# A change to a kernel

A Trainium2 kernel in raw Bass. Each change is traced through the code before it is run; then its result is given, and at the end why.

## The inputs

From the reference program:

~~~python
D_MODEL = 1024
BATCH = 1
SEQ = 512
DEPTH = 1
PLE_DIM = 256
MIX_WIDTH = D_MODEL
ATTN_WIDTH = MIX_WIDTH // 2
SGU_WIDTH = MIX_WIDTH - ATTN_WIDTH
HEAD_DIM = 64
N_ATTN_HEADS = ATTN_WIDTH // HEAD_DIM
N_SGU_GROUPS = 4
SGU_GROUP_DIM = SGU_WIDTH // N_SGU_GROUPS
SGU_CHUNK = 128
DILATION_PAIRS = ((128, 1), (512, 4), (2048, 16))
QBLK = 128
D_FF = ((8 * D_MODEL + 3 * 256 - 1) // (3 * 256)) * 256
PROJ_COLS = 3 * ATTN_WIDTH + 2 * SGU_WIDTH
EPS = 1e-6
NEG = -1e30
DEPTH_2 = 2
N_MIXERS = 2
N_A_LAYERS = (DEPTH_2 + 1) // 2
N_B_LAYERS = DEPTH_2 // 2
Q_BLOCK = 128
SB_HEADS = 16
SB_HEAD_DIM = D_MODEL // SB_HEADS
DSA_HEADS = 16
DSA_LATENT = 128
DSA_V_DIM = D_MODEL // DSA_HEADS
IDX_HEADS = 8
IDX_DIM = 64
TOPK_MAX = 256
DSA_IN = DSA_HEADS * DSA_LATENT + DSA_LATENT + IDX_HEADS * IDX_DIM + IDX_DIM + IDX_HEADS
NUM_BUCKETS = 32
MAX_DISTANCE = 128
FFN_DIM = 2816
CONV_W = 3
RMS_EPS = 1e-6
NEG_2 = -1e30
_drawn_inputs = setup_inputs
def setup_inputs(seed=0):
    out = dict(first_inputs(seed))
    for name, value in second_inputs(seed + 1).items():
        if name != "x":
            out[name + "_2"] = value
    return out
def setup_inputs(seed=0):
    import zlib
    import numpy as np
    out = dict(_drawn_inputs(seed))
    spreads = {}
    factors = {'sgu_ln_g': 3.478,
     'sgu_ln_b': 6.822,
     'b_pe_gate': 8.0,
     'ada_b_2': 6.372,
     'norm_mix_2': 6.356,
     'norm_ffn_2': 4.896,
     'dsa_q_norm_2': 8.0,
     'dsa_k_norm_2': 8.0,
     'rel_bias_2': 5.067,
     'ffn_conv_b_2': 8.0}
    for name, (base, spread) in spreads.items():
        noise = np.random.default_rng([zlib.crc32(name.encode()), seed]).standard_normal(out[name].shape)
        drawn = base * np.exp(spread * noise) if base else spread * noise
        out[name] = __import__('jax').numpy.asarray(drawn.astype(out[name].dtype))
    for name, factor in factors.items():
        out[name] = (out[name] * factor).astype(out[name].dtype)
    return out
~~~

## The kernel

This version passes the check below. Parts that the changes do not touch are left out, as marked.

~~~python
from contextlib import ExitStack
import math
import numpy as np
import concourse.bass as bass
from concourse import mybir
F32 = mybir.dt.float32
F32R = mybir.dt.float32r
BF16 = mybir.dt.bfloat16
U32 = mybir.dt.uint32
ACT = mybir.ActivationFunctionType
ALU = mybir.AluOpType
P = 128
S = 512
D = 1024
DC = D // P
TT = S // P
ATT = 512
A_HEADS, A_HD = 8, 64
GROUPS = 4
FF = 2816
FC = FF // P
PLE = 256
B_HEADS, B_HD = 16, 64
D_HEADS, D_LAT, D_V = 16, 128, 64
IDX_HEADS, IDX_DIM = 8, 64
TOPK = 128
BUCKETS, MAX_DIST = 32, 128
EPS = 1e-6
NEG = -1e30
TAKEN = -3e38
BLOCK = D
RAW = 4
SPLIT = 2
X_PARTS = 4
MOD = 6 * DC
SPAN = 640
ADA_STEP = 8
PHASES = [("z", 4), ("u", 4), ("q", 4), ("k", 4), ("v", 4), ("out1", 8), ("gu1", 2 * FC), ("down1", FC),
          ("pe_proj", 2), ("pe_gate", 8),
          ("bq", 8), ("bk", 8), ("bv", 8), ("out2", 8), ("gu2", 2 * FC), ("down2", FC),
          ("qi", 4), ("ki", 1), ("lat", 1), ("dq", 16), ("uv", 1), ("out3", 8), ("gu3", 2 * FC), ("down3", FC)]
START, _n = {}, 0
for _name, _count in PHASES:
    START[_name] = _n
    _n += _count
N_BLOCKS = _n
COUNT = dict(PHASES)
TILES = [("z", "act", 4), ("u", "act", 4), ("q", "act", 4), ("k", "act", 4), ("v", "act", 4), ("out1", "act", 8),
         ("gu1", "dve", 44), ("pe_proj", "act", 8), ("pe_gate", "act", 8), ("bq", "act", 8), ("bk", "act", 8),
         ("bv", "act", 8), ("out2", "x", 8), ("gu2", "dve", 44), ("qi", "act", 4), ("ki", "act", 1),
         ("lat", "act", 1), ("dq", "act", 16), ("uv", "act", 8), ("out3", "x", 8), ("gu3", "dve", 44)]
FREED, _t = {}, {"act": 0, "dve": 0, "x": 0}
for _name, _eng, _count in TILES:
    FREED[_name] = (_eng, dict(_t))
    _t[_eng] += _count
FREED["end"] = ("act", dict(_t))
SPLITS = [("pre_mix", 8), ("sgu", 4), ("attn", 4), ("pre_ffn", 8), ("down1", FC), ("p", 2), ("pe_gate", 8), ("mix0", 8),
          ("battn", 8), ("ffn0", 8), ("down2", FC), ("mix1", 8), ("dattn", 8), ("ffn1", 8), ("down3", FC)]
SPLIT_AT, _n = {}, 0
for _name, _count in SPLITS:
    SPLIT_AT[_name] = _n
    _n += _count
POOL_LOWS = ["pre_mix", "pre_ffn", "mix0", "ffn0", "mix1", "ffn1"]
POOL_AT = {name: DC // 2 * n for n, name in enumerate(POOL_LOWS)}
LOW_AT, _n = {}, 0
for _name, _count in SPLITS:
    LOW_AT[_name] = _n
    _n += _count // 2 if _name in POOL_LOWS else _count
NORM_GROUPS = {"pre_mix": (8,), "sgu": (4,), "attn": (3, 1), "post_mix": (7, 1), "pre_ffn": (4, 3, 1),
               "post_ffn": (2, 2, 2, 1, 1), "mix0": (7, 1), "ffn0": (7, 1), "mix1": (2, 2, 2, 1, 1), "ffn1": (7, 1)}
NORM_INDEX = {name: n for n, name in enumerate(NORM_GROUPS)}
NORM_CHUNKS = {name: sum(groups) for name, groups in NORM_GROUPS.items()}
SQUARE_AT, GROUP_AT, ADDED_AT, _k, _g = {}, {}, {}, 0, 0
for _name, _groups in NORM_GROUPS.items():
    SQUARE_AT[_name], GROUP_AT[_name], ADDED_AT[_name] = _k, _g, _k - _g
    _k, _g = _k + sum(_groups), _g + len(_groups)
def square_place(name, c):
    before = 0
    for g, size in enumerate(NORM_GROUPS[name]):
        if c < before + size:
            return g, c - before, ADDED_AT[name] + c - g - 1
        before += size
X_AT = {"post_mix": 0, "post_ffn": 8, "pe_gate": 16, "out2": 24, "down2": 32, "out3": 40, "down3": 48}
T_AT = {"pre_mix": 0, "sgu": 8, "attn": 12, "pre_ffn": 16, "mix0": 24, "ffn0": 32, "mix1": 40, "ffn1": 48}
VECS = [("ln_pre_mix", 8), ("attn_out_norm", 4), ("sgu_out_norm", 4), ("ln_post_mix", 8), ("ln_pre_ffn", 8),
# ... lines 86 to 91 left out
N_VECS = _n
CONSTS = ["ident", "ones", "neg_ones", "neg_suffix", "upper", "causal", "strict"]
def two_blocks(nc, x_in, p_in, vecs_in, stream_in, ada_in, consts_in, bias_in, onehot_in, rel_in, wi_in,
               sgu_g_in, sgu_b_in, bs_in, ws_in, c_in, scratch, out):
    ctx = ExitStack()
    def sb(name, shape, dt=F32, stack=None):
        return (stack or ctx).enter_context(nc.sbuf_tensor(name, shape, dt))
    def sem(name):
        return ctx.enter_context(nc.semaphore(name))
    with ctx:
# ... lines 102 to 153 left out
        bank = [ctx.enter_context(nc.psum_tensor(f"bank{i}", [P, S], F32)) for i in range(8)]
# ... lines 155 to 163 left out
        def vec(name, c, n=1):
            return vecs[:, VEC[name] + c:VEC[name] + c + n]
        def mod(layer, which, c):
            return mods[:, layer * MOD + which * DC + c:layer * MOD + which * DC + c + 1]
        def f32(ap):
            return ap.bitcast(F32)
# ... lines 170 to 203 left out
        def freed(name, n):
            eng, before = FREED[name]
            if eng == "x":
                return x_ready, X_AT[name] + n
            return banks_free[eng], 4 + before[eng] + n
        def low_done(name, c):
            if name not in POOL_LOWS:
                return lo_ready, LOW_AT[name] + c + 1
            return (lo_pool_ready, POOL_AT[name] + c // 2 + 1) if c % 2 else (lo_ready, LOW_AT[name] + c // 2 + 1)
        def pe_begin(pe, name):
            before = FREED[name][1]
            pe.wait_ge(banks_free["act"], 4 + before["act"])
            pe.wait_ge(banks_free["dve"], 4 + before["dve"])
        def pe_three_passes(pe, o, lhs_hi, lhs_lo, rhs_hi, rhs_lo, start, stop, **kw):
            pe.matmul(o, lhs_hi, rhs_hi, start=start, stop=False, **kw)
            pe.matmul(o, lhs_hi, rhs_lo, start=False, stop=False, **kw)
            return pe.matmul(o, lhs_lo, rhs_hi, start=False, stop=stop, **kw)
        def pe_tile(pe, name, j, i, split=None, first_bank=0):
            s = (START[name] + j) % SPLIT
            pe.wait_ge(split_ready, START[name] + 1 + i)
            counter, value = freed(name, i - 3)
            pe.wait_ge(counter, value)
            order = (4, 5, 6, 7, 0, 1, 2, 3) if name == "out1" else range(DC)
            for n, k in enumerate(order):
                if split == "attn":
                    pe.wait_ge(*low_done("sgu" if n < 4 else "attn", n % 4))
                elif split is not None:
                    pe.wait_ge(*low_done(split, n))
                m = pe_three_passes(pe, bank[(j + first_bank) % 4][:], w_hi[:, s, k * P:(k + 1) * P], w_lo[:, s, k * P:(k + 1) * P],
                                    a_hi[:, k, :], a_lo[:, k, :], n == 0, n == DC - 1)
            m.then_inc(block_done, 1)
        def pe_tiles(pe, name, split=None):
            n = COUNT[name]
            pe_begin(pe, name)
            if split is not None:
                for j in range(4):
                    pe_tile(pe, name, j, j, split if j == 0 else None)
            done = 4 if split is not None else 0
            if (n - done) // 4 > 1:
                with pe.Fori(done // 4, n // 4) as r:
                    for j in range(4):
                        pe_tile(pe, name, j, r * 4 + j)
                done = n // 4 * 4
            for i in range(done, n):
                pe_tile(pe, name, i % 4, i)
        def pe_token_tiles(pe, name, halves=1):
            pe_begin(pe, name)
            for h in range(halves):
                for b in range(4):
                    i = 4 * h + b
                    s = (START[name] + i) % SPLIT
                    pe.wait_ge(split_ready, START[name] + i + 1)
                    for t in range(TT):
                        if h and b == 0:
                            pe.wait_ge(*freed(name, t + 1))
                        for k2 in range(2):
                            k = 2 * b + k2
                            hi, lo = w_hi[:, s, k2 * S:(k2 + 1) * S], w_lo[:, s, k2 * S:(k2 + 1) * S]
                            xh, xl = a_hi[:, k, t * P:(t + 1) * P], a_lo[:, k, t * P:(t + 1) * P]
                            if name == "z" and t == 0:
                                pe.wait_ge(*low_done("pre_mix", k))
                            m = pe_three_passes(pe, bank[t][:], xh, xl, hi, lo, k == 0, k == DC - 1)
                    m.then_inc(block_done, 1)
        def sum_columns(name):
            return (bank[0] if name in ("post_ffn", "mix1") else bank[4])[:, 0:TT]
        def pe_sum_group(pe, name, g):
            size, before = NORM_GROUPS[name][g], sum(NORM_GROUPS[name][:g])
            if size > 1:
                pe.wait_ge(sq_added, ADDED_AT[name] + before + size - g - 1)
            else:
                pe.wait_ge(sq_ready, SQUARE_AT[name] + before + 1)
            for t in range(TT):
                m = pe.matmul(sum_columns(name)[:, t:t + 1], square_sum[:, (GROUP_AT[name] + g) % 2, t * P:(t + 1) * P], ones[:, 0:1],
                              start=g == t == 0, stop=g == len(NORM_GROUPS[name]) - 1, skip_group_check=True)
            m.then_inc(group_used, 1)
        def pe_spread(pe, name):
            pe.wait_ge(diag_ready, NORM_INDEX[name] + 1)
            pe.matmul(rstd_bank[:], ones, diag[:].rearrange("p t i -> p (t i)"), start=True, stop=True).then_inc(rstd_ready, 1)
        def pe_norm(pe, name, first=0):
            for g in range(first, len(NORM_GROUPS[name])):
                pe_sum_group(pe, name, g)
            pe_spread(pe, name)
        def pe_down(pe, name, n, norm=None):
            def chunk(j, i, start=False, stop=False):
                hi, lo = (first_hi, first_lo) if start else (a_hi[:, j, :], a_lo[:, j, :])
                s = (START[name] + j) % SPLIT
                pe.wait_ge(split_ready, START[name] + 1 + i)
                pe.wait_ge(lo_ready, LOW_AT[name] + 1 + i)
                for c in (4, 5, 6, 7, 0, 1, 2, 3) if start else range(DC):
                    if start and c == 0:
                        pe_begin(pe, {"down1": "pe_proj", "down2": "qi", "down3": "end"}[name])
                    m = pe_three_passes(pe, bank[c][:], w_hi[:, s, c * P:(c + 1) * P], w_lo[:, s, c * P:(c + 1) * P],
                                        hi, lo, start, stop, skip_group_check=True)
                    if stop and c < DC - 1:
                        m.then_inc(down_done, 1)
                    elif c == (3 if start else DC - 1):
                        m.then_inc(block_done, 1)
                    if stop and norm and c in (5, 7):
                        pe_sum_group(pe, norm, c // 2 - 2)
            for j in range(4):
                chunk(j, j, start=j == 0)
            with pe.Fori(1, FC // 4) as r:
                for j in range(4):
                    chunk(j, r * 4 + j)
            for i in range(FC // 4 * 4, FC):
                chunk(i % 4, i, stop=i == FC - 1)
        def attention(name, heads):
            sems = {k: sem(f"{name}_{k}") for k in
                    ("scores", "scaled", "masked", "exp", "rden", "normed", "turned", "copied", "out", "evac")}
            units = [(h, i) for h in range(heads) for i in range(TT)]
            return sems, units
# ... lines 315 to 317 left out
        def out_bank(h):
            return bank[6 + (h // 2) % 2]
# ... lines 320 to 407 left out
        B_PLACE = [(0, 0), (1, 0), (2, 0), (1, 384)]
        B_COLS = [S, S, 256]
        B_ORDER = (1, 2, 0)
        B_TILES = {1: (1, 3), 2: (2,), 0: (0,)}
# ... lines 412 to 415 left out
        def b_bank(h, n):
            return bank[((0, 1, 2), (3, 5, 6))[h % 2][n]]
        def b_slice(flat, slots, h, n, cols=None, at=0):
            o = (h % slots) * 1280 + n * S + at
            return flat[:, o:o + (B_COLS[n] if cols is None else cols)]
        def soft_buf(h, n):
            return b_slice(y_flat, 3, h, n)
        def sp_high(h, n, cols=None, at=0):
            return b_slice(hi_flat, 2, h, n, cols, at)
        def sp_low(h, n, cols=None, at=0):
            return b_slice(lo_flat, 2, h, n, cols, at)
        def weight_buf(h, n, cols=None, at=0):
            return b_slice(bias_flat, 3, h, n, cols, at)
        def b_values(h, j):
            return (tmp, probs_t)[h // 8][:, j, P * (h % 8 // 2):P * (h % 8 // 2) + P]
        def pe_stick(pe):
            for step in range(B_HEADS + 2):
                if step < B_HEADS:
                    h = step
                    for n in B_ORDER:
                        if h >= 2:
                            pe.wait_ge(b_a, 3 * (h - 2) + B_ORDER.index(n) + 1)
                        for j in B_TILES[n]:
                            at = B_PLACE[j][1]
                            w = S - P * j
                            pe.matmul(b_bank(h, n)[:, at:at + w], big[:, 16 + h // 2, j * P:(j + 1) * P],
                                      big[:, h, j * P:S], start=j != 3, stop=True, skip_group_check=True)
                            m = pe.matmul(b_bank(h, n)[:, at:at + P], ident_b[:], strict_b[:], start=False, stop=True,
                                          skip_group_check=True)
                        m.then_inc(b_z, 1)
                if 1 <= step <= B_HEADS:
                    h = step - 1
                    for n in B_ORDER:
                        pe.wait_ge(b_lo, 3 * h + (3 if n == 0 else 2))
                        for j in B_TILES[n]:
                            at = B_PLACE[j][1]
                            for j2 in range(j, TT):
                                n2, at2 = B_PLACE[j2]
                                w = S - P * j2
                                for part in (sp_high, sp_low):
                                    m = pe.matmul(b_bank(h, n)[:, at + P * (j2 - j):at + P * (j2 - j) + w],
                                                  (neg_suffix_r if j2 == j else neg_ones_r)[:], part(h, n2, w, at2),
                                                  start=False, stop=True, skip_group_check=True)
                        m.then_inc(b_e, 1)
                if step >= 2:
                    h = step - 2
                    pe.wait_ge(b_a, 3 * (h + 1))
                    if h >= 2:
                        pe.wait_ge(b_evac, h - 1)
                    o = bank[(4, 7)[h % 2]]
                    for j in range(TT):
                        n, at = B_PLACE[j]
                        w = S - P * j
                        m = pe.matmul(o[:, P * j:S], b_values(h, j), weight_buf(h, n, w, at), start=j == 0, stop=j == TT - 1)
                    m.then_inc(b_out, 1)
# ... lines 471 to 486 left out
        def dve_low_of_bank(v, name, c, b):
            v.wait_ge(hi_ready, SPLIT_AT[name] + c + 1)
            v.tensor_tensor(a_lo[:, c, :], b[:], f32(a_hi[:, c, :]), ALU.subtract).then_inc(lo_ready, 1)
# ... lines 490 to 511 left out
        def act_squares(a, name, srcs, waits):
            for c, src in enumerate(srcs):
                a.wait_ge(*waits(c))
                act_square(a, name, c, src)
        def act_square(a, name, c, src):
            g, place, added = square_place(name, c)
            g += GROUP_AT[name]
            if place == 0:
                if g >= 2:
                    a.wait_ge(group_used, g - 1)
                dst = square_sum[:, g % 2, :]
            else:
                if added >= 2:
                    a.wait_ge(sq_added, added - 1)
                dst = squares[:, added % 2, :]
            a.activation(dst, src, ACT.Square).then_inc(sq_ready, 1)
        def inverse_index(name):
            return NORM_INDEX[name] + 2 * (name == "ffn1")
        def act_rms(a, name):
            a.wait_ge(inverse_step, 5 * inverse_index(name) + 1)
            a.activation(rms[:, 0, :], rms[:, 1, :], ACT.Sqrt).then_inc(rms_ready, 1)
        def dve_inverse(v, steps, sums, width, rms_done, n):
            mean, r, a, b = (steps[:, k, :] for k in range(1, 5))
            v.tensor_scalar(mean, sums, 1.0 / width, EPS, ALU.mult, ALU.add).then_inc(inverse_step, 1)
            v.wait_ge(*rms_done)
            v.reciprocal(r, steps[:, 0, :]).then_inc(inverse_step, 1)
            v.wait_ge(inverse_step, 5 * n + 2)
            v.scalar_tensor_tensor(a, r, -0.5, mean, ALU.mult, ALU.mult).then_inc(inverse_step, 1)
            v.wait_ge(inverse_step, 5 * n + 3)
            v.tensor_tensor(b, a, r, ALU.mult).then_inc(inverse_step, 1)
            v.wait_ge(inverse_step, 5 * n + 4)
            v.scalar_tensor_tensor(mean, b, 1.5, r, ALU.add, ALU.mult).then_inc(inverse_step, 1)
            v.wait_ge(inverse_step, 5 * n + 5)
        def dve_diag(v, name, add=True):
            s = NORM_INDEX[name]
            if add:
                dve_add_squares(v, name)
            v.wait_ge(group_used, GROUP_AT[name] + len(NORM_GROUPS[name]))
            dve_inverse(v, rms, sum_columns(name), P * NORM_CHUNKS[name], (rms_ready, s + 1), inverse_index(name))
            dve_write_diag(v).then_inc(diag_ready, 1)
            v.wait_ge(rstd_ready, s + 1)
        def dve_add_square(v, name, c):
            g, place, added = square_place(name, c)
            if place:
                v.wait_ge(sq_ready, SQUARE_AT[name] + c + 1)
                if place > 1:
                    v.wait_ge(sq_added, added)
                group = square_sum[:, (GROUP_AT[name] + g) % 2, :]
                v.tensor_tensor(group, group, squares[:, added % 2, :], ALU.add).then_inc(sq_added, 1)
        def dve_add_squares(v, name):
            for c in range(NORM_CHUNKS[name]):
                dve_add_square(v, name, c)
        def dve_write_diag(v):
            return v.tensor_tensor(diag[:], ident.unsqueeze(1).broadcast_to([P, TT, P]),
                                   rms[:, 1, :].unsqueeze(2).broadcast_to([P, TT, P]), ALU.mult)
        def write_low(e, sem_done, split, c, shift=None, first=0):
            e.wait_ge(hi_ready, SPLIT_AT[split] + c + 1)
            hi, lo = f32(a_hi[:, first + c, :]), a_lo[:, first + c, :]
            if shift is None:
                e.tensor_tensor(lo, tmp[:, c % 4, :], hi, ALU.subtract).then_inc(sem_done, 1)
            else:
                e.scalar_tensor_tensor(lo, tmp[:, c % 4, :], shift(c), hi, ALU.add, ALU.subtract).then_inc(sem_done, 1)
        def dve_scale_split(v, name, split, chunks, srcs, gain, shift=None, first=0):
            shared = split in POOL_LOWS
            for c in range(chunks + 1):
                if c < chunks:
                    if shared and c in (5, 7):
                        v.wait_ge(*low_done(split, c - 4))
                    v.scalar_tensor_tensor(tmp[:, c % 4, :], srcs(c), gain(c), rstd_bank[:], ALU.mult, ALU.mult).then_inc(scaled_ready, 1)
                if c >= 1 and not (shared and (c - 1) % 2):
                    write_low(v, lo_ready, split, c - 1, shift, first)
        def act_high(a, name, chunks, shift=None, first=0):
            for c in range(chunks):
                a.wait_ge(scaled_ready, T_AT[name] + c + 1)
                if shift is None:
                    a.activation(a_hi[:, first + c, :], tmp[:, c % 4, :], ACT.Copy).then_inc(hi_ready, 1)
                elif c % 2 == 0:
                    a.activation(a_hi[:, first + c, :], tmp[:, c % 4, :], ACT.Identity, bias=shift(c)).then_inc(hi_ready, 1)
                else:
                    a.activation(a_hi[:, first + c, :], tmp[:, c % 4, :], ACT.Identity, bias=shift(c))
                    a.activation(tmp[:, c % 4, :], tmp[:, c % 4, :], ACT.Identity, bias=shift(c)).then_inc(hi_ready, 1)
        first_hi, first_lo = lat_hi[:], lat_lo[:]
        def act_split_first_hidden(a, name):
            if name == "down1":
                a.wait_ge(*freed("gu1", 2))
            else:
                a.wait_ge(hidden_ready, 2 + FC * (name == "down3") + 1)
            a.activation(first_hi, big[:, 0, :], ACT.Copy).then_inc(hi_ready, 1)
        def dve_split_first_hidden(v, name):
            v.wait_ge(hi_ready, SPLIT_AT[name] + 1)
            v.tensor_tensor(first_lo, big[:, 0, :], f32(first_hi), ALU.subtract).then_inc(lo_ready, 1)
        def act_split_hidden(a, name):
            for t in range(1, FC):
                if t == 1:
                    a.wait_ge(block_done, START[name])
                if t >= 5:
                    a.wait_ge(block_done, START[name] + t - 3)
                if name == "down1":
                    a.wait_ge(*freed("gu1", 2 * t + 2))
                else:
                    a.wait_ge(hidden_ready, 2 + FC * (name == "down3") + t + 1)
                a.activation(a_hi[:, t % 4, :], big[:, t, :], ACT.Copy).then_inc(hi_ready, 1)
        def dve_split_hidden(v, name):
            for t in range(1, FC):
                v.wait_ge(hi_ready, SPLIT_AT[name] + t + 1)
                v.tensor_tensor(a_lo[:, t % 4, :], big[:, t, :], f32(a_hi[:, t % 4, :]), ALU.subtract).then_inc(lo_ready, 1)
        def wait_down(e, n, c):
            if c < DC - 1:
                e.wait_ge(down_done, (DC - 1) * n + c + 1)
            else:
                e.wait_ge(block_done, START[("down1", "down2", "down3")[n]] + FC)
# ... lines 623 to 631 left out
            def load(j, b):
                sp.wait_ge(split_ready, b - (RAW - 1))
                sp.dma_start(raw[:, j, :], stream_in[bass.ds(b, 1)].rearrange("o p n -> (o p) n")).then_inc(raw_landed[j], 16)
# ... lines 635 to 644 left out
        def _(pool):
            def split(j, s, b, turn, wait=True):
                pool.wait_ge(raw_landed[j], turn * 16 + 16)
                if wait:
                    pool.wait_ge(block_done, b - (SPLIT - 1))
                pool.sem_inc(split_begun, 1)
                pool.tensor_scalar(w_hi[:, s, :], raw[:, j, :], 1.0, 1.0, ALU.mult, ALU.mult).then_inc(high_ready, 1)
                pool.wait_ge(high_ready, b + 1)
                pool.tensor_tensor(w_lo[:, s, :], raw[:, j, :], f32(w_hi[:, s, :]), ALU.subtract).then_inc(split_ready, 1)
            def pool_lows(name):
                for c in range(1, DC, 2):
                    write_low(pool, lo_pool_ready, name, c)
            def split_stream(first, end):
                turns = (end - first) // RAW
                with pool.Fori(0, turns) as r:
                    for j in range(first, first + RAW):
                        split(j % RAW, j % SPLIT, r * RAW + j, r + j // RAW)
                for b in range(first + turns * RAW, end):
                    split(b % RAW, b % SPLIT, b, b // RAW)
# ... lines 664 to 667 left out
            for b in range(SPLIT):
                split(b, b, b, 0, wait=False)
            pool_lows("pre_mix")
            split_stream(SPLIT, START["gu1"] + SPLIT)
# ... lines 672 to 679 left out
            pool_lows("mix0")
            split_stream(START["bq"] + SPLIT, START["out2"] + SPLIT)
            for h in range(B_HEADS):
                for n in (1, 2, 0):
                    pool.wait_ge(b_hi, 3 * h + (1, 2, 0).index(n) + 1)
                    if h >= 2 and n == 1:
                        pool.wait_ge(b_e, 3 * (h - 1))
                    pool.tensor_tensor(sp_low(h, n), soft_buf(h, n), f32(sp_high(h, n)), ALU.subtract).then_inc(b_lo, 1)
            split_stream(START["out2"] + SPLIT, START["gu2"] + SPLIT)
            pool_lows("ffn0")
            split_stream(START["gu2"] + SPLIT, START["qi"] + SPLIT)
            pool_lows("mix1")
            split_stream(START["qi"] + SPLIT, START["gu3"] + SPLIT)
            pool_lows("ffn1")
            split_stream(START["gu3"] + SPLIT, N_BLOCKS)
        @block.tensor
        def _(pe):
            pe.wait_ge(masks_ready, 4)
            pe_norm(pe, "pre_mix")
            pe.wait_ge(onehot_landed, 32)
            big_flat = big[:].rearrange("p c s -> p (c s)")
# ... lines 701 to 704 left out
            pe_token_tiles(pe, "z")
            pe_tiles(pe, "u")
            pe_tiles(pe, "q")
            pe.wait_ge(z_normed, 2 * 16 + TT)
            pe.wait_ge(ws_masked, 1)
            for g in range(GROUPS):
# ... lines 711 to 713 left out
                    m = pe.matmul(bank[5 + g % 3][:, i * P:(i + 1) * P], big[:, 16 + i, g * P:(g + 1) * P], ws[:, g, :],
                                  start=True, stop=True)
                m.then_inc(mixed_ready, 1)
            pe_tiles(pe, "k")
            pe_token_tiles(pe, "v")
            pe_norm(pe, "sgu")
            pe.wait_ge(*freed("v", 4))
            pe.wait_ge(mixed_step, 4)
            pe.wait_ge(zeroed, 2)
            pe_attention(pe, a_sems, a_units,
                         lambda h, i: big[:, h, i * P:(i + 1) * P],
                         lambda h, cols: big[:, 16 + h // 2, 0:cols],
                         lambda h, j: big[:, 8 + j, h * A_HD:(h + 1) * A_HD],
                         lambda u: y[:, u % 4, :], None, lambda c: (a_sems["evac"], c + 1))
            pe_norm(pe, "attn")
            pe_tiles(pe, "out1", "attn")
            pe_norm(pe, "post_mix")
            pe_norm(pe, "pre_ffn")
            pe_tiles(pe, "gu1", "pre_ffn")
            pe_down(pe, "down1", 0, norm="post_ffn")
            for g in range(2, 5):
                pe_sum_group(pe, "post_ffn", g)
            pe.wait_ge(down_taken, 8)
            pe.wait_ge(inverse_step, 5 * NORM_INDEX["post_ffn"] + 1)
            pe_begin(pe, "pe_proj")
            pe.wait_ge(*low_done("p", 1))
            for b in range(2):
                s = (START["pe_proj"] + b) % SPLIT
                pe.wait_ge(split_ready, START["pe_proj"] + b + 1)
                for t in range(4):
                    pe.wait_ge(*freed("pe_proj", 4 * b + t - 3))
                    for k in range(2):
                        o = (2 * t + k) * P
                        m = pe_three_passes(pe, bank[t][:], w_hi[:, s, o:o + P], w_lo[:, s, o:o + P],
                                            a_hi[:, 4 + k, :], a_lo[:, 4 + k, :], k == 0, k == 1)
                    m.then_inc(*((pe_ready, 1) if t < 3 else (block_done, 1)))
                    if b == 0 and t == 1:
                        pe_spread(pe, "post_ffn")
            pe_tiles(pe, "pe_gate", "pe_gate")
            pe_norm(pe, "mix0")
            pe_tiles(pe, "bq", "mix0")
            pe_tiles(pe, "bk")
            pe_token_tiles(pe, "bv", 2)
            pe.wait_ge(*freed("bv", 8))
            pe.wait_ge(zeroed, 4)
            pe_stick(pe)
            pe_tiles(pe, "out2", "battn")
            pe_norm(pe, "ffn0")
            pe_tiles(pe, "gu2", "ffn0")
            pe_down(pe, "down2", 1, norm="mix1")
            pe_norm(pe, "mix1", 2)
            pe_tiles(pe, "qi", "mix1")
            pe_tiles(pe, "ki")
            pe.wait_ge(wi_split, 2)
            for t in range(TT):
                for k in range(DC):
                    m = pe_three_passes(pe, bank[7][:, t * 8:(t + 1) * 8], a_hi[:, k, t * P:(t + 1) * P],
                                        a_lo[:, k, t * P:(t + 1) * P], wi_hi[:, k, :], wi_lo[:, k, :], k == 0, k == DC - 1)
            m.then_inc(wi_ready, 1)
            def index_scores(n):
                i, h = 1 + n // IDX_HEADS, n % IDX_HEADS
                cols = P * (i + 1)
                if n == 0:
                    pe.wait_ge(*freed("ki", 1))
                    pe.wait_ge(index_init, 8)
                if n >= 2:
                    pe.wait_ge(relu_ready, n - 1)
                pe.matmul(bank[(4, 6)[n % 2]][:, 0:cols], big[:, 16 + h // 2, i * P:(i + 1) * P], tmp[:, 2 + h % 2, 0:cols],
                          start=True, stop=True).then_inc(index_ready, 1)
            def head_sum(m):
                pe.wait_ge(qsq_ready, m + 1)
                for t in range(TT):
                    p = pe.matmul(head_sums[:, m * TT + t:m * TT + t + 1], tmp[:, m % 2, t * P:(t + 1) * P], ones[:, 0:1],
                                  start=t == 0, stop=True, skip_group_check=True)
                p.then_inc(qsum_ready, 1)
            pe_begin(pe, "lat")
            pe_tile(pe, "lat", 0, 0)
            for i in range(D_HEADS):
                pe_tile(pe, "dq", i % 4, i, first_bank=1)
                if i == 1:
                    pe.wait_ge(k_diag_ready, 1)
# ... lines 795 to 807 left out
                                        w_hi[:, s, h * S:(h + 1) * S], w_lo[:, s, h * S:(h + 1) * S], True, True)
                    if h == 0 or t < 3:
                        m.then_inc(uv_ready, 1)
            m.then_inc(block_done, 1)
            pe.wait_ge(*freed("uv", 8))
            pe.wait_ge(selected, 4)
            pe.wait_ge(k_scaled, 1)
            pe.wait_ge(inverse_step, 5 * 10 + 1)
            pe_attention(pe, d_sems, d_units,
                         lambda h, i: big[:, h, i * P:(i + 1) * P],
                         lambda h, cols: k_lat[:, 0:cols],
                         lambda h, j: big[:, 16 + 2 * j + h // 8, 64 * (h % 8):64 * (h % 8) + 64],
                         lambda u: probs_t[:, u % 4, :],
                         lambda i, cols: not_selected[:, i, 0:cols],
                         lambda c: low_done("dattn", c), read="scaled")
            pe_tiles(pe, "out3", "dattn")
            pe_norm(pe, "ffn1")
            pe_tiles(pe, "gu3", "ffn1")
            pe_down(pe, "down3", 2)
        def act_tile(a, name, n, b, dst, func=ACT.Copy, **kw):
            a.wait_ge(block_done, b + 1)
            a.activation(dst, bank[n % 4][:], func, **kw).then_inc(banks_free["act"], 1)
        def act_query_pair(a, name, c, scale):
            a.wait_ge(block_done, START[name] + c + 1)
            for half in range(2):
                rows = slice(64 * half, 64 * half + 64)
                m = a.activation(big[rows, 2 * c + half, :], bank[c % 4][rows, :], ACT.Copy, scale=scale)
            m.then_inc(banks_free["act"], 1)
        def ada_load(a, n, m):
            a.dma_start(y_flat[:, m * D:(m + 1) * D], ada_in[bass.ds(n, 1)].rearrange("o p k -> (o p) k")).then_inc(ada_landed[m], 16)
        def act_conv(a, layer):
            phase = "gu2" if layer == 0 else "gu3"
            a.preload_act_table(ACT.Silu)
            def turn(r, split=False):
                for jj in range(2):
                    a.wait_ge(hidden_ready, layer * FC + jj + 1 + 2 * r)
                    for g in range(2):
                        n = 2 * jj + g
                        col = VEC["conv"] + (layer * FC + jj) * 8 + 4 * g
                        a.wait_ge(block_done, START[phase] + n + 1 + 4 * r)
                        a.activation(tmp[:, n, :], bank[n][:], ACT.Identity, bias=vecs[:, bass.ds(r * 16 + (col + 3), 1)],
                                     scale=vecs[:, bass.ds(r * 16 + (col + 2), 1)]).then_inc(conv_base, 1)
                    counter, value = freed(phase, 2 * jj + 1)
                    a.wait_ge(counter, value + 4 * r)
                    a.activation(tmp[:, 2 * jj, :], tmp[:, 2 * jj, :], ACT.Silu).then_inc(silu_ready, 1)
                    if split and jj == 0:
                        act_split_first_hidden(a, "down2" if layer == 0 else "down3")
            with a.Fori(0, FC // 2 - 1) as r:
                turn(r)
            turn(FC // 2 - 1, split=True)
        def act_x_square(a, name, update, c):
            a.wait_ge(x_ready, X_AT[update] + c + 1)
            act_square(a, name, c, x[:, c, :])
        def act_x_squares(a, name, update):
            act_squares(a, name, [x[:, c, :] for c in range(DC)], lambda c: (x_ready, X_AT[update] + c + 1))
        def act_stream_squares(a, name, n, tile_ready, done):
            for c in range(DC):
                tile_ready(c)
                b = bank[c % n][:]
                act_square(a, name, c, b)
                a.activation(y[:, c, :], b, ACT.Copy).then_inc(done, 1)
        @block.scalar
        def _(a):
# ... lines 871 to 918 left out
            def a_evacuate(a, c):
                a.activation(big[:, c, :], bank[6 + c % 2][:], ACT.Copy).then_inc(a_sems["evac"], 1)
            act_attention(a, a_sems, a_units, lambda u: y[:, u % 4, :], 0, a_evacuate)
            act_squares(a, "attn", [big[:, c, :] for c in range(4)], lambda c: (a_sems["evac"], c + 1))
            act_rms(a, "attn")
            act_high(a, "attn", 4)
            act_stream_squares(a, "post_mix", 4, lambda c: a.wait_ge(block_done, START["out1"] + c + 1), banks_free["act"])
            act_rms(a, "post_mix")
            act_x_squares(a, "pre_ffn", "post_mix")
            act_rms(a, "pre_ffn")
            act_high(a, "pre_ffn", DC)
            a.preload_act_table(ACT.Silu)
            def silu_turn(r, split=False):
                for jj in range(2):
                    for m in range(4):
                        a.wait_ge(ada_done, r * ADA_STEP + (ADA_STEP + 4 * jj + m - 3))
                        ada_load(a, r * ADA_STEP + (ADA_STEP + 4 * jj + m), m)
                    a.wait_ge(block_done, START["gu1"] + 2 * jj + 1 + 4 * r)
                    a.activation(tmp[:, 2 * jj, :], bank[2 * jj][:], ACT.Silu).then_inc(silu_ready, 1)
                    if split and jj == 0:
                        act_split_first_hidden(a, "down1")
# ... lines 940 to 1000 left out
            def head_square(m):
                b = START["lat"] if m == 0 else START["dq"] + m - 1
                a.wait_ge(block_done, b + 1)
                if m >= 2:
                    a.wait_ge(qsum_ready, m - 1)
                a.activation(tmp[:, m % 2, :], bank[m % 4][:], ACT.Square).then_inc(qsq_ready, 1)
                if m == 0:
                    a.activation(lat_hi[:], bank[0][:], ACT.Copy).then_inc(lat_split, 1)
                a.activation(k_lat[:] if m == 0 else big[:, m - 1, :], bank[m % 4][:], ACT.Copy).then_inc(banks_free["act"], 1)
            def index_relu(n):
                cols = P * (2 + n // IDX_HEADS)
                a.wait_ge(index_ready, n + 1)
                if n >= 4:
                    a.wait_ge(index_added, n - 3)
                a.activation(probs_t[:, n % 4, 0:cols], bank[(4, 6)[n % 2]][:, 0:cols], ACT.Relu).then_inc(relu_ready, 1)
# ... lines 1016 to 1033 left out
            def d_evacuate(a, c):
                a.activation(a_hi[:, c, :], bank[6 + c % 2][:], ACT.Copy).then_inc(hi_ready, 1)
            a.wait_ge(inverse_step, 5 * 11)
            act_attention(a, d_sems, d_units, lambda u: probs_t[:, u % 4, :], n_stat // 2, d_evacuate,
                          scale=lambda h, i: q_rms[:, 1, h * TT + i:h * TT + i + 1])
            act_x_squares(a, "ffn1", "out3")
            act_rms(a, "ffn1")
            act_high(a, "ffn1", DC, shift=lambda c: mod(1, 3, c))
            act_conv(a, 1)
            act_split_hidden(a, "down3")
        def dve_post_norm(v, name, n, norm=None):
            g = "ln_" + name
            for c in range(DC + 1):
                if c < DC:
                    v.scalar_tensor_tensor(tmp[:, c % 4, :], y[:, c, :], vec(g, c), rstd_bank[:], ALU.mult, ALU.mult).then_inc(post_step, 1)
                if c >= 1:
                    v.wait_ge(post_step, DC * n + c)
                    v.tensor_tensor(x[:, c - 1, :], x[:, c - 1, :], tmp[:, (c - 1) % 4, :], ALU.add).then_inc(x_ready, 1)
                if norm and c >= 2:
                    dve_add_square(v, norm, c - 2)
            if norm:
                dve_add_square(v, norm, DC - 1)
        def dve_ada(v, n, m, part):
            w = y_flat[:, m * D:(m + 1) * D]
            v.tensor_tensor_reduce(w, w, cond[:], 1.0, 0.0, ALU.mult, ALU.add, ada_part[:, part:part + 1]).then_inc(ada_done, 1)
        def dve_conv(v, layer):
            phase = "gu2" if layer == 0 else "gu3"
            def turn(r, split=False):
                for jj in range(2):
                    for g in range(2):
                        n = 2 * jj + g
                        col = VEC["conv"] + (layer * FC + jj) * 8 + 4 * g
                        v.wait_ge(conv_base, layer * 2 * FC + n + 1 + 4 * r)
                        v.scalar_tensor_tensor(tmp[:, n, 1:S], bank[n][:, 0:S - 1], vecs[:, bass.ds(r * 16 + (col + 1), 1)],
                                               tmp[:, n, 1:S], ALU.mult, ALU.add).then_inc(conv_step, 1)
                        v.wait_ge(conv_step, layer * 2 * FC + n + 1 + 4 * r)
                        v.scalar_tensor_tensor(tmp[:, n, 2:S], bank[n][:, 0:S - 2], vecs[:, bass.ds(r * 16 + col, 1)],
                                               tmp[:, n, 2:S], ALU.mult, ALU.add).then_inc(banks_free["dve"], 1)
                    counter, value = freed(phase, 2 * jj + 2)
                    v.wait_ge(counter, value + 4 * r)
                    v.wait_ge(silu_ready, FC + layer * FC + jj + 1 + 2 * r)
                    v.tensor_tensor(big[:, bass.ds(r * 2 + jj, 1), :].rearrange("p o s -> p (o s)"), tmp[:, 2 * jj, :],
                                    tmp[:, 2 * jj + 1, :], ALU.mult).then_inc(hidden_ready, 1)
                    if split and jj == 0:
                        dve_split_first_hidden(v, "down2" if layer == 0 else "down3")
            with v.Fori(0, FC // 2 - 1) as r:
                turn(r)
            turn(FC // 2 - 1, split=True)
        def dve_residual(v, update, layer, which, ready, n, norm=None):
            for c in range(DC):
                ready(c)
                v.scalar_tensor_tensor(x[:, c, :], bank[c % n][:], mod(layer, which, c), x[:, c, :], ALU.mult,
                                       ALU.add).then_inc(x_ready, 1)
                if norm and c:
                    dve_add_square(v, norm, c - 1)
            if norm:
                dve_add_square(v, norm, DC - 1)
        @block.vector
        def _(v):
            v.wait_ge(consts_landed, 16)
            v.tensor_copy(ident_b[:], ident).then_inc(masks_ready, 1)
            v.tensor_copy(strict_b[:], strict).then_inc(masks_ready, 1)
            v.tensor_copy(neg_ones_r[:], neg_ones).then_inc(masks_ready, 1)
            v.tensor_copy(neg_suffix_r[:], neg_suffix).then_inc(masks_ready, 1)
            dve_diag(v, "pre_mix")
            v.wait_ge(vecs_landed, 16)
            dve_scale_split(v, "pre_mix", "pre_mix", DC, lambda c: x[:, c, :], lambda c: vec("ln_pre_mix", c))
            v.wait_ge(rows_landed, 64)
            v.tensor_tensor(ws[:], ws[:], upper.unsqueeze(1).broadcast_to([P, GROUPS, P]), ALU.mult).then_inc(ws_masked, 1)
# ... lines 1103 to 1140 left out
            dve_diag(v, "sgu")
            v.wait_ge(block_done, START["out1"])
            dve_scale_split(v, "sgu", "sgu", 4, lambda c: big[:, 12 + c, :], lambda c: vec("sgu_out_norm", c), first=4)
            v.wait_ge(bias_landed, 16)
# ... lines 1145 to 1150 left out
            dve_scale_split(v, "pre_ffn", "pre_ffn", DC, lambda c: x[:, c, :], lambda c: vec("ln_pre_ffn", c))
            def product_turn(r, split=False):
                for jj in range(2):
                    v.wait_ge(silu_ready, jj + 1 + 2 * r)
# ... lines 1155 to 1199 left out
            for c in range(DC):
                v.wait_ge(hi_ready, SPLIT_AT["battn"] + c + 1)
                v.tensor_tensor(a_lo[:, c, :], big[:, 2 * c, :], f32(a_hi[:, c, :]), ALU.subtract).then_inc(lo_ready, 1)
            dve_residual(v, "out2", 0, 2, lambda c: v.wait_ge(block_done, START["out2"] + c + 1), 4, "ffn0")
            dve_diag(v, "ffn0", add=False)
            dve_scale_split(v, "ffn0", "ffn0", DC, lambda c: x[:, c, :], lambda c: gains[:, 1, c:c + 1], lambda c: mod(0, 3, c))
# ... lines 1206 to 1223 left out
            def index_add(n):
                i, h = 1 + n // IDX_HEADS, n % IDX_HEADS
                cols = P * (i + 1)
                v.wait_ge(relu_ready, n + 1)
                if n == 0:
                    v.wait_ge(wi_taken, 1)
                    v.wait_ge(index_init, 8)
                else:
                    v.wait_ge(index_added, n)
                v.scalar_tensor_tensor(big[:, 20 + i, 0:cols], probs_t[:, n % 4, 0:cols], wi[:, i, h:h + 1], big[:, 20 + i, 0:cols],
                                       ALU.mult, ALU.add).then_inc(index_added, 1)
# ... lines 1235 to 1267 left out
            dve_attention(v, d_sems, d_units, lambda h, cols: (y if h < 8 else bias)[:, h % 8, cols - 1::-1], n_stat // 2,
                          low=lambda v, c: dve_low_of_bank(v, "dattn", c, bank[6 + c % 2]),
                          scaled=True)
            dve_residual(v, "out3", 1, 2, lambda c: v.wait_ge(block_done, START["out3"] + c + 1), 4, "ffn1")
            dve_diag(v, "ffn1", add=False)
            dve_scale_split(v, "ffn1", "ffn1", DC, lambda c: x[:, c, :], lambda c: gains[:, 3, c:c + 1], lambda c: mod(1, 3, c))
# ... lines 1274 to 1276 left out
def constant_tiles():
    i = np.arange(P)
    row, col = i[:, None], i[None, :]
    tiles = {"ident": row == col, "ones": np.ones((P, P)), "neg_ones": -np.ones((P, P)),
             "neg_suffix": np.where(row >= col, -1.0, 0.0), "upper": col >= row,
             "causal": np.where(col > row, NEG, 0.0), "strict": np.where(row >= col, NEG, 0.0)}
    return np.stack([np.asarray(tiles[n], np.float32) for n in CONSTS], axis=1)
def first_bias():
    p, m = np.arange(P)[:, None], np.arange(S)[None, :]
    dist = p - (m - (S - P))
    count = (dist <= 128) * 1 + (dist % 4 == 0) * 1 + (dist % 16 == 0) * 1
    valid = (dist >= 0) & (count > 0)
    slopes = 2.0 ** (-8.0 * (np.arange(A_HEADS) + 1.0) / A_HEADS)
    b = -slopes[None, :, None] * dist[:, None, :] + np.log(np.maximum(count, 1))[:, None, :]
    return np.where(valid[:, None, :], b, NEG).astype(np.float32)
def bucket_onehot():
    dist = np.maximum(np.arange(SPAN) - (P - 1), 0)
    exact = BUCKETS // 2
    nf = np.maximum(dist, 1).astype(np.float32)
    large = exact + (np.log(nf / np.float32(exact)) / np.float32(math.log(MAX_DIST / exact)) * (BUCKETS - exact)).astype(np.int32)
    bucket = np.where(dist < exact, dist, np.minimum(large, BUCKETS - 1))
    hot = (np.arange(BUCKETS)[:, None] == bucket[None, :]) & (np.arange(SPAN) >= P - 1)[None, :]
    return hot.astype(np.float32)
def tile_blocks(w):
    k, n = w.shape
    return w.reshape(k // P, P, n // P, P).transpose(2, 1, 0, 3).reshape(n // P, P, k)
def token_blocks(w):
    k, n = w.shape
    return w.reshape(k // 256, 2, P, n // S, S).transpose(3, 0, 2, 1, 4).reshape(-1, P, BLOCK)
def chunked(v):
    return v.reshape(-1, P).T
def pair_blocks(w):
    n = w.shape[1] // 2
    return np.stack([tile_blocks(w[:, :n]), tile_blocks(w[:, n:])], axis=1).reshape(-1, P, BLOCK)
# ... lines 1311 to 1320 left out
        "out1": tile_blocks(a["w_out"][0]), "gu1": pair_blocks(a["w_gate_up"][0]), "down1": a["w_down"][0].reshape(FC, P, D),
# ... lines 1322 to 1324 left out
        "out2": tile_blocks(a["sb_w_out_2"][0]),
# ... lines 1326 to 1328 left out
        "out3": tile_blocks(a["dsa_w_out_2"][0]),
# ... lines 1330 to 1332 left out
def vectors(a):
    conv_w = a["ffn_conv_w_2"].reshape(2, 3, 2, FC, P)
    conv_b = a["ffn_conv_b_2"].reshape(2, 1, 2, FC, P)
    conv = np.concatenate([conv_w, conv_b], axis=1).transpose(4, 0, 3, 2, 1).reshape(P, -1)
    parts = [conv if name == "conv" else chunked(a[name]) for name, _ in VECS]
    return np.concatenate(parts, axis=1)
def feature_major(t, n):
    return t.reshape(S, n, P).transpose(2, 1, 0)
def kernel(**inputs):
# ... lines 1342 to 1364 left out
    args = [nc.dram_tensor(k, v.shape, F32, kind="ExternalInput").ap() for k, v in arrays.items()]
    scratch = nc.dram_tensor("rel_rows", (D_HEADS, SPAN), F32, kind="Internal").ap()
    out = nc.dram_tensor("out", (P, DC, S), F32, kind="ExternalOutput").ap()
# ... lines 1368 to 1372 left out
~~~

## The check

Each version is built for the chip and then run in the instruction-level simulator with its race detector on. The run must end, and the outputs must be finite and agree with the reference within bounds. A version can fail by a data race, a semaphore race, a deadlock, NaN or inf, wrong values, a read of memory that it has not written, or a refusal by the build. The simulator fills memory that was never written with NaN and refuses most reads of bytes that still belong to an earlier tile. The race detector takes semaphore waits and drains, with what follows from them, as order. Queue order serves between TensorE's matmuls and transposes, except in the row-tile case below; on another engine it does not order a compute instruction's write after an earlier compute instruction's read, whatever the distance. It also counts as data races, when nothing orders them, two engines on one PSUM bank and 32-partition quadrant, reads included; two matmuls from different row tiles of one tiling mode into one bank and quadrant; and two Pool instructions in which different Q7 cores both read or both write the same 16 partitions, the cores being counted from each operand's start partition. A wait on an engine's compute instruction covers its earlier compute instructions. Most reads of SBUF or PSUM bytes last written under another tensor's name are refused, padding included.

## Change 1, to the kernel above

~~~diff
--- before.py
+++ after.py
@@ -66,7 +66,7 @@
 for _name, _count in SPLITS:
     LOW_AT[_name] = _n
     _n += _count // 2 if _name in POOL_LOWS else _count
-NORM_GROUPS = {"pre_mix": (8,), "sgu": (4,), "attn": (3, 1), "post_mix": (7, 1), "pre_ffn": (4, 3, 1),
+NORM_GROUPS = {"pre_mix": (8,), "sgu": (4,), "attn": (3, 1), "post_mix": (7, 1), "pre_ffn": (2, 2, 2, 1, 1),
                "post_ffn": (2, 2, 2, 1, 1), "mix0": (7, 1), "ffn0": (7, 1), "mix1": (2, 2, 2, 1, 1), "ffn1": (7, 1)}
 NORM_INDEX = {name: n for n, name in enumerate(NORM_GROUPS)}
 NORM_CHUNKS = {name: sum(groups) for name, groups in NORM_GROUPS.items()}
@@ -218,7 +218,7 @@
             pe.matmul(o, lhs_hi, rhs_hi, start=start, stop=False, **kw)
             pe.matmul(o, lhs_hi, rhs_lo, start=False, stop=False, **kw)
             return pe.matmul(o, lhs_lo, rhs_hi, start=False, stop=stop, **kw)
-        def pe_tile(pe, name, j, i, split=None, first_bank=0):
+        def pe_tile(pe, name, j, i, split=None, first_bank=0, norm=None):
             s = (START[name] + j) % SPLIT
             pe.wait_ge(split_ready, START[name] + 1 + i)
             counter, value = freed(name, i - 3)
@@ -229,10 +229,12 @@
                     pe.wait_ge(*low_done("sgu" if n < 4 else "attn", n % 4))
                 elif split is not None:
                     pe.wait_ge(*low_done(split, n))
+                if norm and n == DC - 2:
+                    pe_sum_group(pe, norm, 0)
                 m = pe_three_passes(pe, bank[(j + first_bank) % 4][:], w_hi[:, s, k * P:(k + 1) * P], w_lo[:, s, k * P:(k + 1) * P],
                                     a_hi[:, k, :], a_lo[:, k, :], n == 0, n == DC - 1)
             m.then_inc(block_done, 1)
-        def pe_tiles(pe, name, split=None):
+        def pe_tiles(pe, name, split=None, norm=None):
             n = COUNT[name]
             pe_begin(pe, name)
             if split is not None:
@@ -245,7 +247,7 @@
                         pe_tile(pe, name, j, r * 4 + j)
                 done = n // 4 * 4
             for i in range(done, n):
-                pe_tile(pe, name, i % 4, i)
+                pe_tile(pe, name, i % 4, i, norm=norm if i == n - 1 else None)
         def pe_token_tiles(pe, name, halves=1):
             pe_begin(pe, name)
             for h in range(halves):
@@ -578,7 +580,7 @@
                     if shared and c in (5, 7):
                         v.wait_ge(*low_done(split, c - 4))
                     v.scalar_tensor_tensor(tmp[:, c % 4, :], srcs(c), gain(c), rstd_bank[:], ALU.mult, ALU.mult).then_inc(scaled_ready, 1)
-                if c >= 1 and not (shared and (c - 1) % 2):
+                if c >= 1 and not (shared and c % 2 == 0):
                     write_low(v, lo_ready, split, c - 1, shift, first)
         def act_high(a, name, chunks, shift=None, first=0):
             for c in range(chunks):
@@ -726,8 +728,8 @@
                          lambda h, j: big[:, 8 + j, h * A_HD:(h + 1) * A_HD],
                          lambda u: y[:, u % 4, :], None, lambda c: (a_sems["evac"], c + 1))
             pe_norm(pe, "attn")
-            pe_tiles(pe, "out1", "attn")
-            pe_norm(pe, "post_mix")
+            pe_tiles(pe, "out1", "attn", norm="post_mix")
+            pe_norm(pe, "post_mix", 1)
             pe_norm(pe, "pre_ffn")
             pe_tiles(pe, "gu1", "pre_ffn")
             pe_down(pe, "down1", 0, norm="post_ffn")
@@ -757,8 +759,8 @@
             pe.wait_ge(*freed("bv", 8))
             pe.wait_ge(zeroed, 4)
             pe_stick(pe)
-            pe_tiles(pe, "out2", "battn")
-            pe_norm(pe, "ffn0")
+            pe_tiles(pe, "out2", "battn", norm="ffn0")
+            pe_norm(pe, "ffn0", 1)
             pe_tiles(pe, "gu2", "ffn0")
             pe_down(pe, "down2", 1, norm="mix1")
             pe_norm(pe, "mix1", 2)
@@ -820,8 +822,8 @@
                          lambda u: probs_t[:, u % 4, :],
                          lambda i, cols: not_selected[:, i, 0:cols],
                          lambda c: low_done("dattn", c), read="scaled")
-            pe_tiles(pe, "out3", "dattn")
-            pe_norm(pe, "ffn1")
+            pe_tiles(pe, "out3", "dattn", norm="ffn1")
+            pe_norm(pe, "ffn1", 1)
             pe_tiles(pe, "gu3", "ffn1")
             pe_down(pe, "down3", 2)
         def act_tile(a, name, n, b, dst, func=ACT.Copy, **kw):
~~~

### Trace

1. Hunks in diff order.
 - `NORM_GROUPS["pre_ffn"]` goes from `(4, 3, 1)` to `(2, 2, 2, 1, 1)`. This moves the later `GROUP_AT` and `ADDED_AT`, which feed `group_used`, `sq_added`, `square_sum` and `squares`.
 - `pe_tile` gains `norm`. At `n == DC - 2` it issues `pe_sum_group(pe, norm, 0)`, which waits on `sq_added`, writes `bank[4]` and increments `group_used`.
 - `pe_tiles` gains `norm` and hands it to tile `i == n - 1` of the remainder loop only.
 - `dve_scale_split` has its odd/even condition reworded; it touches `a_lo` and `lo_ready`.
 - out1, out2 and out3 pass `norm` "post_mix", "ffn0" and "ffn1", and the following `pe_norm` starts at group 1.

2. Regrouping, numbers.
 - Old pre_ffn: 3 groups and 5 adds. New: 5 groups and 3 adds.
 - `SQUARE_AT` is unchanged: post_mix 16, pre_ffn 24, post_ffn 32, mix0 40, ffn0 48.
 - `GROUP_AT`: post_mix 4, pre_ffn 6, post_ffn 11 (was 9), mix0 16, ffn0 18.
 - `ADDED_AT`: post_mix 12, pre_ffn 18, post_ffn 21 (was 23), mix0 24, ffn0 30.
 - Both shifts are even, so the `% 2` slots of later norms are kept, and the printed users compute their counts from these tables.

3. Does the regrouped pre_ffn still order its buffers?
 - `pe_sum_group` waits are `sq_added` 19, 20, 21 for groups 0 to 2, then `sq_ready` 31 and 32 for the single-chunk groups.
 - Chunk 4 opens group 8 and waits `group_used >= 7`, which is group 6 used, the previous tenant of slot 0. Chunk 6 opens group 9 and waits 8; chunk 7 opens group 10 and waits 9.
 - `squares[added % 2]` is guarded by `sq_added >= added - 1`.
 - Is there a cycle with `dve_post_norm`? If it is called with norm pre_ffn, the add of chunk 1 comes at trip c = 3 and needs only the square of chunk 1, which follows `x_ready` from trip 2. PE can then use group 6 and release chunk 4. No ring forms there; the call itself is in lines left out.

4. Reworded condition. The old skip was `(c - 1) % 2` true, so c even. The new skip is `c % 2 == 0`. For c = 1, 2, 7, 8 both give write, skip, write, skip. The two are equivalent, and `lo_ready` counts stay.

5. Which tile carries the sum? out1, out2 and out3 have COUNT 8 and a split, so `done` becomes 4. `(8 - 4) // 4 > 1` is false, so the loop runs i = 4 to 7 and i = 7 gets `norm`. Group 0 is issued exactly once and `pe_norm(..., 1)` issues group 1, so no group is lost or doubled.

6. PSUM of the inserted sum.
 - Tile 7 accumulates into `bank[3]`; the sums go to `bank[4][:, 0:4]`.
 - The sum's `start=True` clears written-bits of bank 4 only, per the Trainium skill's PSUM page, so the open group in bank 3 is untouched. Nothing else in the tile writes bank 4 before group 1 adds to it.
 - For out1, the earlier read of bank 4 by `dve_inverse` for attn precedes `diag_ready`, which PE waited on in `pe_spread`. Operands are the same fp32 matmuls as before.

7. out1 with post_mix: can PE pass the new wait?
 - It needs `sq_added >= 12 + 6 = 18`, the adds of chunks 1 to 6.
 - ACT squares chunk 6 in `act_stream_squares` after `block_done` 20 + 7 = 27, which tile 6 gives. Chunk 0 needs `group_used >= 3`, already given by attn's first group.
 - Squares 0 to 6 therefore do not need tile 7. `dve_add_squares` in `dve_diag` runs on `sq_ready` and `sq_added` alone, so it would also not need tile 7. The DVE call for post_mix lies in lines left out, so this place is not fully closed, but the printed helpers show no cycle.

8. out2 with ffn0: can PE pass the new wait here?
 - START["out2"] is 128. `NORM_GROUPS["ffn0"]` is `(7, 1)`, so `sq_added` must reach 30 + 0 + 7 − 0 − 1 = 36, that is, adds for all of chunks 1 to 6.
 - The adds come from `dve_residual(v, "out2", 0, 2, lambda c: v.wait_ge(block_done, START["out2"] + c + 1), 4, "ffn0")`; the following `dve_diag(v, "ffn0", add=False)` makes none.
 - Each trip runs `ready(c)`, the x update, then `if norm and c: dve_add_square(v, norm, c - 1)`.
 - c = 0: waits 129, no add. c = 1: waits 130, handles chunk 0 (place 0, no increment). c = 2: waits 131, adds chunk 1, giving 31. Middle, c = 4: waits 133, adds chunk 3, giving 33. c = 6: waits 135, adds chunk 5, giving 35.
 - c = 7: `ready(7)` waits `block_done >= 136`, and only after that comes `dve_add_square(v, norm, 6)`, which would give 36.

9. Who brings `block_done` to 136? Only `m.then_inc(block_done, 1)` at the end of tile 7 of out2. Inside tile 7, before n = 6, PE sits in `pe.wait_ge(sq_added, 36)`. PE holds 135 and waits for 36; DVE holds 35 and waits for 136. Both streams are in order and each wait stands ahead of the other's increment.

10. Could anything else raise either counter? In the printed code `sq_added` is incremented only by `dve_add_square` on DVE, which is blocked at trip 7. `block_done` increments are all on PE. Pool's weight splits only read `block_done`, and ACT's squares give only `sq_ready`. The ring is closed on every schedule.

11. out3 with ffn1 repeats the pattern: `dve_residual(v, "out3", ...)` has the same trip order and `NORM_GROUPS["ffn1"]` is `(7, 1)`. It would block the same way but is never reached.

12. Weighing. The regrouping, the reworded condition and the bank 4 sums show no fault in the printed lines. The out2 ring is certain: chunk 6's square is added only after DVE has seen tile 7 finish, while tile 7 now needs that add to finish. Nothing found earlier competes with it, so the forecast is a hang in out2's last tile.

Verdict before the run: it deadlocks (chance of passing: 3 in 100).

### Result

The version deadlocked.

~~~text
DeadlockException: Deadlock detected!
simulate(): machine quiescent with 41 timeline(s) still parked — deadlock:
  core 0 I-10541: parked on SemWait { wait: SyncWait { sync_type: semaphore, id: 108, ant_name: Some("block_done"), wait_mode: sem_ge_imm, wait_value: Some(136), wait_reg: None }, receive_overhead_ns: 7 }
  core 0 I-11802: parked on SemWait { wait: SyncWait { sync_type: semaphore, id: 107, ant_name: Some("split_ready"), wait_mode: sem_ge_reg, wait_value: None, wait_reg: Some("SP_tmp_76") }, receive_overhead_ns: 0 }
  core 0 I-4140: parked on SemWait { wait: SyncWait { sync_type: semaphore, id: 127, ant_name: Some("sq_added"), wait_mode: sem_ge_imm, wait_value: Some(36), wait_reg: None }, receive_overhead_ns: 29 }
[cut]
~~~

## Trying a fix

Steps 8 and 9 found this ring: I-4140 waiting for `sq_added` 36 is PE, I-10541 waiting for `block_done` 136 is DVE. `split_ready` is SP's loader behind them; the message is cut there. Chunk 6's add must precede `ready(7)`; `dve_residual` also covers out3.

~~~diff
--- before.py
+++ after.py
@@ -1084,9 +1084,9 @@
         def dve_residual(v, update, layer, which, ready, n, norm=None):
             for c in range(DC):
+                if norm and c:
+                    dve_add_square(v, norm, c - 1)
                 ready(c)
                 v.scalar_tensor_tensor(x[:, c, :], bank[c % n][:], mod(layer, which, c), x[:, c, :], ALU.mult,
                                        ALU.add).then_inc(x_ready, 1)
-                if norm and c:
-                    dve_add_square(v, norm, c - 1)
             if norm:
                 dve_add_square(v, norm, DC - 1)
~~~

Chunk 6's add then needs only its square, which follows trip 6 and `block_done` 135, so `sq_added` reaches 36 without tile 7. Add order, counts and buffers stay. The risk is down2 with mix1, whose residual call is left out: its adds merely come before the next bank's wait, and group 0's use still needs only chunk 1's add. A later fault in out3, not yet reached, is the remaining doubt. Chance of passing: 91 in 100.

The patched version passed the check.

The run bears out that moving the add ends the ring, and that out3 then completes; the patch was not run on a chip. "needs only its square" is false: `dve_add_square` for chunk 6 also waits for `sq_added` 35, DVE's own earlier add. The fault is cured with the change kept whole, but where chunk c − 1 does not open a group, the update of chunk c now waits for the square of c − 1. What was said of down2 rested on a left-out call.

## Why change 1 failed

Each in-order stream waited ahead of the increment that the other needed; the rule comes from the code. In the passing kernel `pe_norm(pe, "ffn0")` came after all of out2, so the last tile finished before PE asked for any add of ffn0.

A chip would hang too (not run): the debugging page of the Trainium skill lists unsatisfiable semaphore waits as a cause of hangs.

The trace in hindsight. The forecast before the change's run was right, and steps 8 and 9 decided it. Step 7 rested on left-out lines for the post_mix call on DVE; the patched version leaves that call alone and passes, so out1 has no ring in the simulator. The same pass bears out steps 3, 4 and 6 there. Step 11's second ring, out3 with ffn1, was not reached in the failing run; the patched version does not have it, because out3 calls the same `dve_residual`.

To carry over. When a wait is moved ahead of an increment in its own stream, here a sum's wait ahead of a tile's completion, check that every increment it waits for can be made without that later one.
